# A change to a kernel

A Trainium2 kernel in Tile for eight cores. Each change is traced through the code before it is run; then its result is given, and at the end why.

## The inputs

From the reference program:

~~~python
D_MODEL = 2048
BATCH = 1
SEQ = 512
DEPTH = 1
CHUNK = 64
N_META = 16
D_RWKV = 1024
RWKV_HEAD = 64
N_RWKV_HEADS = D_RWKV // RWKV_HEAD
D_DECAY_LORA = 64
D_AAA_LORA = 64
D_CONV = 1024
CONV_GROUP = 64
CONV_WIDTH = 3
RMS_EPS = 1e-6
LNX_EPS = 64e-5
RW_COLS = 4 * D_RWKV + D_DECAY_LORA + D_AAA_LORA
CV_COLS = 4 * D_CONV
IN_COLS = RW_COLS + CV_COLS
D_MIX = D_RWKV + D_CONV
kernel_name = "hymba_rwkv7_shortconv_block"
_drawn_inputs = setup_float32
def setup_float32(seed: int = 0) -> dict:
    key = jax.random.key(0)
    ks = jax.random.split(key, 20)
    f32 = jnp.float32
    x = jax.random.normal(ks[0], (BATCH, SEQ, D_MODEL), f32)
    meta_tokens = jax.random.normal(ks[1], (N_META, D_MODEL), f32)
    norm_in_g = 1.0 + 0.05 * jax.random.normal(ks[2], (DEPTH, D_MODEL), f32)
    w_in = jax.random.normal(ks[3], (DEPTH, D_MODEL, IN_COLS), f32) * D_MODEL ** -0.5
    mu_shift = jax.random.uniform(ks[4], (DEPTH, RW_COLS), f32)
    w0 = jax.random.uniform(ks[5], (DEPTH, D_RWKV), f32, minval=-6.0, maxval=1.0)
    w_lora_up = jax.random.normal(ks[6], (DEPTH, D_DECAY_LORA, D_RWKV), f32) * D_DECAY_LORA ** -0.5
    a0 = 0.1 * jax.random.normal(ks[7], (DEPTH, D_RWKV), f32)
    a_lora_up = jax.random.normal(ks[8], (DEPTH, D_AAA_LORA, D_RWKV), f32) * D_AAA_LORA ** -0.5
    k_k = 0.85 + 0.05 * jax.random.normal(ks[9], (DEPTH, D_RWKV), f32)
    k_a = 1.0 + 0.05 * jax.random.normal(ks[10], (DEPTH, D_RWKV), f32)
    r_k = 0.1 * jax.random.normal(ks[11], (DEPTH, N_RWKV_HEADS, RWKV_HEAD), f32)
    lnx_g = 1.0 + 0.05 * jax.random.normal(ks[12], (DEPTH, D_RWKV), f32)
    lnx_b = 0.01 * jax.random.normal(ks[13], (DEPTH, D_RWKV), f32)
    conv_w = jax.random.normal(ks[14], (DEPTH, CONV_WIDTH, D_CONV), f32) * CONV_WIDTH ** -0.5
    w_out = jax.random.normal(ks[15], (DEPTH, D_MIX, D_MODEL), f32) * D_MIX ** -0.5
    norm_f_g = 1.0 + 0.05 * jax.random.normal(ks[16], (D_MODEL,), f32)
    return {"x": x, "meta_tokens": meta_tokens, "norm_in_g": norm_in_g, "w_in": w_in,
            "mu_shift": mu_shift, "w0": w0, "w_lora_up": w_lora_up, "a0": a0,
            "a_lora_up": a_lora_up, "k_k": k_k, "k_a": k_a, "r_k": r_k,
            "lnx_g": lnx_g, "lnx_b": lnx_b, "conv_w": conv_w, "w_out": w_out,
            "norm_f_g": norm_f_g}
def setup_float32(seed=0):
    import zlib
    import numpy as np
    out = dict(_drawn_inputs(seed))
    spreads = {}
    factors = {'w_lora_up': 3.754,
     'a0': 5.063,
     'k_k': 12.272,
     'k_a': 3.761,
     'lnx_g': 3.981,
     'lnx_b': 28.445}
    for name, (base, spread) in spreads.items():
        noise = np.random.default_rng([zlib.crc32(name.encode()), seed]).standard_normal(out[name].shape)
        drawn = base * np.exp(spread * noise) if base else spread * noise
        out[name] = __import__('jax').numpy.asarray(drawn.astype(out[name].dtype))
    for name, factor in factors.items():
        out[name] = (out[name] * factor).astype(out[name].dtype)
    return out
def setup_inputs():
    return {k: jnp.asarray(v).astype(jnp.bfloat16) for k, v in setup_float32(0).items()}
~~~

## The kernel

This version passes the check below. Parts that the changes do not touch are left out, as marked.

~~~python
import numpy as np
import ml_dtypes
from concourse import mybir
import concourse.bass as bass
from concourse.libnrt import PhysicalAddress, get_dma_mask_from_physical
SH = ("core_a", "core_b", "hbm")
GROUPS = [list(range(8))]
BF = mybir.dt.bfloat16
F32 = mybir.dt.float32
# ... lines 10 to 19 stand in the diff
    }
def _consts():
    c = {}
    i64 = np.zeros((128, 64)); cen = np.zeros((128, 64)); mn = np.zeros((128, 128)); mb = np.zeros((128, 64)); mi = np.zeros((128, 64))
    t = np.arange(64)
    for h in range(2):
        for s in range(64):
            p = 64 * h + s
            i64[p, s] = 1
            cen[p, :] = -1.0 / 64
            cen[p, s] += 1
            mn[p, :64] = -1.0 * (t < s); mn[p, 64:] = -1.0 * (s < t)
            mb[p] = s < t
            mi[p] = s <= t
    c["i64"] = i64; c["cen"] = cen; c["mn"] = mn; c["mb"] = mb; c["mi"] = mi
    bo = np.zeros((128, 128)); bo[:64, :64] = 1; bo[64:, 64:] = 1
    c["bones"] = bo; c["bmean"] = bo / 64
    off, cur = {}, 0
    for k, v in c.items():
# ... lines 39 to 54 stand in the diff
        pa = PhysicalAddress.from_phys(arm.pa.host_device_id * 8 + q, node_id=arm.node_id_4)
        if pa.to_logical() == node_base + r:
            return pa
def kernel(tc, ins, outs):
    nc = tc.nc
    V, S, P, T = nc.vector, nc.scalar, nc.gpsimd, nc.tensor
    pid = nc.partition_id()
    out = outs[0]
    x, meta, w_in = ins["x"][0], ins["meta_tokens"], ins["w_in"][0]
    cst, off = _consts()
    cdram = nc.inline_tensor(cst.astype(ml_dtypes.bfloat16), name="cst_tab")
    sdram = nc.inline_tensor(_select(), name="sel_tab")
    from contextlib import ExitStack
    with ExitStack() as es:
        sb = es.enter_context(tc.sbuf_pool(name="sb", bufs=1))
        wk = es.enter_context(tc.sbuf_pool(name="wk", bufs=2))
        pp = es.enter_context(tc.psum_pool(name="pp", bufs=2))
        pr = es.enter_context(tc.psum_pool(name="pr", bufs=1))
        es.enter_context(tc.manual_schedule(engines={mybir.EngineType.PE, mybir.EngineType.Activation, mybir.EngineType.DVE}))
        def tl(name, shape, dt=BF):
            return sb.tile(shape, dt, name=name)
        def pslot(name, shape, dt=F32):
            return pp.tile(shape, dt, name=name, tag="pp")
        def pbank(name, shape, tag, dt=F32):
            return pr.tile(shape, dt, name=name, tag=tag)
        def after(late, *early):
            for e in early:
                tc.add_manual_dep(late.ins, e.ins.name, mybir.DependencyInfo(mybir.DependencyClass.NoSync, mybir.DependencyReason.DATA), reason="order")
        LNEXP, EXPTANH = "natural_log_exp_and_others", "exp_and_others"
        def table(name, prev):
            i = S.preload_act_table_set(name)
            after(i, prev)
            return i
        S.preload_act_table_set(LNEXP)
# ... lines 89 to 99 stand in the diff
        C = {k: ct[:, o:o + n] for k, (o, n) in off.items()}
        dma = nc.sync.dma_start
# ... lines 102 to 108 stand in the diff
                wt[j] = wk.tile([128, 16, 128], BF, name=f"w_{j}", tag="w", bufs=5)
            if gate is not None:
                V.tensor_copy(wt[j][0:1, ks[0], 0:1], gate)
# ... lines 112 to 125 stand in the diff
        gdma(out=prow[9:10, :], in_=ins["r_k"][:].rearrange("a h n -> a (h n)"))
        gdma(out=prow[10:11, :], in_=ins["lnx_g"][:, :])
        gdma(out=prow[11:12, :], in_=ins["lnx_b"][:, :])
        gdma(out=prow[12:15, :], in_=ins["conv_w"][0])
        for j, nm in enumerate(["a0", "k_k", "k_a"]):
            gdma(out=prow[6 + j:7 + j, :], in_=ins[nm][:, :])
        lup = tl("lup", [128, 128])
        def late_loads():
            V.tensor_copy(ct[0:1, 0:1], zsb[0:1, 0:1])
            dma(out=ct[:], in_=cdram[:, :])
            loadw("r", zsb[0:1, 0:1], (0, 8))
            loadw("r", None, (8, 16))
            for j in ["gc", "g", "hc", "Cg", "Bg"]:
                loadw(j)
# ... lines 140 to 154 stand in the diff
            mix[b, hf] = tl(f"mix{b}{hf}", [128, 256])
# ... lines 156 to 164 stand in the diff
        epsb = tl("epsb", [128, 4], F32)
        V.memset(epsb[:, 0:1], 1e-6)
        V.memset(epsb[:, 1:2], 64e-5)
        V.memset(epsb[:, 2:3], 16.0 * float(np.log(2.0)))
        V.memset(epsb[:, 3:4], 2.0 ** -64)
        eps_in, eps_ln, b_kk, tiny = (epsb[:, j:j + 1] for j in range(4))
        smask = tl("smask", [128, L])
# ... lines 172 to 239 stand in the diff
                    return
                j, done = Fill.todo[0]
                if j == "Bg":
                    last(done)
                    continue
                if Fill.ps is None:
                    Fill.ps, Fill.k = pslot("psp", [128, 2, 512]), 0
# ... lines 247 to 277 stand in the diff
            V.scalar_tensor_tensor(p_[j][:, 16:L], in0=src[:, 1:513], scalar=mu1[:, mi:mi + 1], in1=t1[j][:, 16:L], op0=ALU.mult, op1=ALU.add)
        pad = {j: tl(f"pad_{j}", [128, 48 + L]) for j in ("v", "al", "be", "ka", "rho")}
        for j in ("v", "al", "be", "ka"):
            P.memset(pad[j][:, 0:48], 0.0)
        p_ = {j: tl(f"p_{j}", [128, L]) for j in ("k", "r", "g")}
        p_["v"] = pad["v"][:, 48:48 + L]
        kt, v_, r_, g_ = p_["k"], p_["v"], p_["r"], p_["g"]
        sq = tl("sq", [128, L]); rho = pad["rho"][:, 48:48 + L]; kp = tl("kp", [128, L]); rk1 = tl("rk1", [128, 512]); rr = tl("rr", [128, 512])
        tg = tl("tg", [128, 512]); sg = tl("sg", [128, 512])
        tgc = tl("tgc", [128, L]); sgc = tl("sgc", [128, L]); hc = tl("hc", [128, L]); u = tl("u", [128, L])
        marks = {}
        cc3 = [tl(f"cc{j}", [128, 512]) for j in range(3)]
        c1 = tl("c1", [128, 512]); c2 = tl("c2", [128, 512])
        def done_r(ps):
            Fill.late.append((lambda: shift0f("r", ps, 0), lambda: shift1f("r", ps, 0)))
            Fill.late.append((None, products))
        def products():
            V.tensor_tensor(rho[:, 16:L], in0=r_[:, 16:L], in1=Pb[:, 17:L + 1], op=ALU.mult)
            S.activation(rr[:], r_[:, 16:L], AF.Copy, scale=col(9))
            P.tensor_tensor(rk1[:], in0=rr[:], in1=kp[:, 16:L], op=ALU.mult)
        def done_g(ps):
            Fill.late.append((lambda: shift0f("g", ps, 3), lambda: shift1f("g", ps, 3)))
            Fill.late.append((None, gate0))
            Fill.late.append((None, gate))
        def gate0():
            marks["tg"] = S.activation(tg[:], g_[:, 16:L], AF.Tanh, scale=0.5)
        def gate():
            V.tensor_scalar(tg[:], tg[:], 0.5, 0.5, op0=ALU.mult, op1=ALU.add)
            V.tensor_tensor(sg[:], in0=tg[:], in1=g_[:, 16:L], op=ALU.mult)
        def flush():
            preflush()
            if Fill.late:
                post = Fill.late.pop(0)[1]
                Fill.pre = False
                post()
        def preflush():
            if Fill.late and not Fill.pre:
                Fill.pre = True
                if Fill.late[0][0]:
                    Fill.late[0][0]()
        def done_gc(ps):
            def tanh():
                after(S.activation(tgc[:, 16:L], ps, AF.Tanh, scale=0.5), pre4)
            def gated():
                V.scalar_tensor_tensor(sgc[:, 16:L], in0=tgc[:, 16:L], scalar=1.0, in1=ps, op0=ALU.add, op1=ALU.mult)
                last_loads()
            Fill.late += [(None, tanh), (None, gated)]
        def done_hc(ps):
            S.activation(hc[:, 14:L], ps, AF.Copy)
        def done_Cg(ps):
            for t0, t1 in ((14, 272), (272, L)):
                V.tensor_tensor(u[:, t0:t1], in0=hc[:, t0:t1], in1=ps[:, t0 - 14:t1 - 14], op=ALU.mult)
            for _ in conv(0):
                pass
        def conv(hf):
            o, t = slice(256 * hf, 256 * hf + 256), lambda d: slice(16 + 256 * hf - d, 272 + 256 * hf - d)
            S.activation(cc3[0][:, o], u[:, t(2)], AF.Copy, scale=cwh[:, 0:1])
            V.tensor_scalar(cc3[1][:, o], u[:, t(1)], cwh[:, 1:2], None, op0=ALU.mult)
            yield
            V.scalar_tensor_tensor(c1[:, o], in0=u[:, t(0)], scalar=cwh[:, 2:3], in1=cc3[1][:, o], op0=ALU.mult, op1=ALU.add)
            yield
# ... lines 339 to 349 stand in the diff
                norm2(1, c)
                for _ in c:
                    pass
        Fill.todo = [("r", done_r), ("gc", done_gc), ("g", done_g), ("hc", done_hc), ("Cg", done_Cg), ("Bg", done_Bg)]
        psk, psv = (pslot("psp", [128, 2, 512]) for _ in range(2))
# ... lines 355 to 361 stand in the diff
        mu1 = tl("mu1", [128, 5], F32)
        V.tensor_scalar(mu1[:], prm[:, 0:5], -1.0, 1.0, op0=ALU.mult, op1=ALU.add)
        hw = tl("hw", [128, 4], F32)
        V.tensor_scalar(hw[:], prm[:, 5:9], 0.5, None, op0=ALU.mult)
        ka1 = tl("ka1", [128, 1], F32)
        V.tensor_scalar(ka1[:], prm[:, 8:9], -0.5, 1.0, op0=ALU.mult, op1=ALU.add)
        kkh = tl("kkh", [128, 1], F32)
        V.tensor_scalar(kkh[:], prm[:, 7:8], 0.5, None, op0=ALU.mult)
        cwh = tl("cwh", [128, 3], F32)
        V.tensor_scalar(cwh[:], prm[:, 12:15], 0.5, None, op0=ALU.mult)
# ... lines 372 to 389 stand in the diff
        V.memset(Pb[:, 0:1], 1.0)
        kPe = tl("kPe", [128, L])
        aa = tl("aa", [128, L]); fk = tl("fk", [128, L]); kaP = tl("kaP", [128, L]); fkP = tl("fkP", [128, L])
        al, be, ka = (pad[j][:, 48:48 + L] for j in ("al", "be", "ka"))
        c5 = float(0.5 * np.exp(-0.5))
        span = ((0, 272), (272, L))
        pup = {}
        def lora(hf):
# ... lines 398 to 408 stand in the diff
            n2[hf] = pbank("n2", [128, span[hf][1] - span[hf][0]], ("a1", "b1")[hf])
            T.matmul(n2[hf][:], lhsT=bkk[:], rhs=sq[:, sl], start=True, stop=True)
        def kunit(hf):
            sl = slice(*span[hf])
            after(S.activation(n2s[:, sl], n2[hf][:], AF.Ln, scale=float(2.0 ** 32), bias=tiny), pre2)
            i = S.activation(ri[:, sl], n2s[:, sl], AF.Exp, scale=-0.5, bias=b_kk)
            V.scalar_tensor_tensor(kr[:, sl], in0=ri[:, sl], scalar=1e12, in1=kt[:, sl], op0=ALU.min, op1=ALU.mult)
            return i
        def decay0(hf, E):
            sl = slice(*span[hf])
            E.tensor_scalar(lw[:, sl], th[:, sl], -c5, -c5, op0=ALU.mult, op1=ALU.add)
        def decay1(hf):
            sl = slice(*span[hf])
            V.tensor_tensor_scan(cum[:, sl], smask[:, sl], lw[:, sl], 0.0, op0=ALU.mult, op1=ALU.add)
        def incontext(hf, E):
            sl = slice(*span[hf])
            E.tensor_scalar(aa[:, sl], tha[:, sl], kkh[:], kkh[:], op0=ALU.mult, op1=ALU.add)
            E.tensor_scalar(fk[:, sl], tha[:, sl], hw[:, 3:4], ka1[:], op0=ALU.mult, op1=ALU.add)
        def powers(hf):
            t0, t1 = span[hf]
            sl = slice(t0, t1)
            S.activation(Pb[:, 1 + t0:1 + t1], cum[:, sl], AF.Exp)
            S.activation(Pn[:, sl], cum[:, sl], AF.Exp, scale=-1.0)
            cs, c0, cn = (slice(16, 272, 64), 0, 5) if hf == 0 else (slice(272, L, 64), 5, 4)
            marks["exp"] = S.activation(PC[:, c0:c0 + cn], cum[:, 15 + 64 * c0:t1:64], AF.Exp)
            V.tensor_scalar(kPe[:, sl], Pb[:, sl], col(7), None, op0=ALU.mult)
            V.tensor_copy(kPe[:, cs], col(7).to_broadcast([128, 4]))
            E = (V, P)[hf]
            E.tensor_tensor(kaP[:, sl], in0=aa[:, sl], in1=Pn[:, sl], op=ALU.mult)
            E.tensor_tensor(fkP[:, sl], in0=fk[:, sl], in1=Pn[:, sl], op=ALU.mult)
        def rates(hf):
            sl = slice(*span[hf])
# ... lines 441 to 452 stand in the diff
        decay0(0, V)
        decay1(0)
        lora_tanh(0, 1)
        lora(1)
        lora_tanh(1, 0)
        pre2 = table(LNEXP, lora_tanh(1, 1))
        incontext(0, P)
# ... lines 460 to 466 stand in the diff
        shift0("v", vv, 2)
        decay1(1)
        shift1("v", vv, 2)
        for hf in range(2):
            kunit(hf)
            powers(hf)
            rates(hf)
        pre4 = table(EXPTANH, marks["exp"])
        fill(16)
        hs = lambda h, n: slice(64 * h, 64 * h + n)
        class Grp:
            def __init__(g, gi, t0, n, c, tags):
                g.eff = 64 if gi else 16
                g.gi, g.t0, g.n, g.c, g.tags = gi, t0, n, c, tags
                g.ci = {0: 0, 1: 1, 2: 5}[gi]
                g.steps = 3 if gi == 2 else n
                g.rows = [hs(0, c), hs(1, c)] if c < 64 else [slice(0, 128)]
                if gi:
                    g.GT = tl(f"GT_{gi}", [128, n, 128])
                    P.memset(g.GT[:], 0.0)
            def t(g, q):
                return slice(48 + g.t0 + q * g.c, 48 + g.t0 + (q + 1) * g.c)
            def ps(g, nm, shape, w):
                return pr.tile(shape, F32, name=nm, tag=g.tags[w])
            def sbt(g, nm, shape, bufs=1):
                return wk.tile(shape, BF, name=f"{nm}_{g.gi}", bufs=bufs)
            def each(g, fn):
                for q in range(g.n):
                    for h in range(2):
                        fn(q, hs(h, g.c), hs(h, 64))
            def inverse(g):
                n, c = g.n, g.c
                pN = g.ps("pN", [128, 2, n, c], 0)
                def f(q, o, ch):
                    T.matmul(pN[o, 0, q], lhsT=pad["al"][ch, g.t(q)], rhs=pad["be"][ch, g.t(q)], start=True, stop=True)
                    T.matmul(pN[o, 1, q], lhsT=pad["be"][ch, g.t(q)], rhs=pad["al"][ch, g.t(q)], start=True, stop=True)
                g.each(f)
                PQ = g.sbt("PQ", [128, 2, n, c], 2)
                mn = C["mn"].rearrange("p (a b) -> p a b", a=2)
                for rw in g.rows:
                    m = rw.stop - rw.start
                    V.tensor_tensor(PQ[rw], in0=pN[rw], in1=mn[rw, :, 0:c].unsqueeze(2).to_broadcast([m, 2, n, c]), op=ALU.mult)
                pB = g.ps("pB", [128, 512], 1)
                pb_ = pB[:, 0:n * c].rearrange("p (a b) -> p a b", a=n); pk = pB[:, 256:256 + n * 64].rearrange("p (a b) -> p a b", a=n)
                def f(q, o, ch):
                    T.matmul(pb_[o, q], lhsT=pad["ka"][ch, g.t(q)], rhs=pad["al"][ch, g.t(q)], start=True, stop=True)
                    T.matmul(pk[o, q], lhsT=pad["ka"][ch, g.t(q)], rhs=C["i64"][ch, :], start=True, stop=True)
                g.each(f)
                g.B3 = g.sbt("B3", [128, n, c])
                R = g.sbt("R", [128, n, c], 2)
                g.tr = g.sbt("tr", [128, 4, n, 64])
                for rw in g.rows:
                    S.activation(g.tr[rw, 2], pk[rw], AF.Copy)
                for rw in g.rows:
                    m = rw.stop - rw.start
                    V.tensor_tensor(g.B3[rw], in0=pb_[rw], in1=C["mb"][rw, 0:c].unsqueeze(1).to_broadcast([m, n, c]), op=ALU.mult)
                    V.tensor_tensor(R[rw], in0=PQ[rw, 1], in1=C["i64"][rw, 0:c].unsqueeze(1).to_broadcast([m, n, c]), op=ALU.add)
                yield
                def square(PQ, m_):
                    kk = 2 if 2 * m_ < g.eff else 1
                    pn = g.ps("pn", [128, 2, n, c], 0)
                    def f(q, o, ch):
                        T.matmul(pn[o, 0, q], lhsT=PQ[o, 1, q], rhs=PQ[o, 0, q], start=True, stop=True)
                        if kk == 2:
                            T.matmul(pn[o, 1, q], lhsT=PQ[o, 0, q], rhs=PQ[o, 1, q], start=True, stop=True)
                    g.each(f)
                    Pm = g.sbt("PQ", [128, 2, n, c], 2)
                    for rw in g.rows:
                        S.activation(Pm[rw, 0:kk], pn[rw, 0:kk], AF.Copy)
                    return Pm
                PQ = square(PQ, 2)
                p4 = g.ps("p4", [128, 2, n, 64], 1)
                for w, src in enumerate(["al", "be"]):
                    g.each(lambda q, o, ch: T.matmul(p4[o, w, q], lhsT=pad[src][ch, g.t(q)], rhs=C["i64"][ch, :], start=True, stop=True))
                for rw in g.rows:
                    S.activation(g.tr[rw, 0:2], p4[rw], AF.Copy)
                yield
                m_ = 2
                while m_ < g.eff:
                    Pn_ = square(PQ, 2 * m_) if 2 * m_ < g.eff else None
                    pR = g.ps("pR", [128, n, c], 1)
                    g.each(lambda q, o, ch: T.matmul(pR[o, q], lhsT=PQ[o, 0, q], rhs=R[o, q], start=True, stop=True))
                    Rn = g.sbt("R", [128, n, c], 2)
                    for rw in g.rows:
                        V.tensor_tensor(Rn[rw], in0=pR[rw], in1=R[rw], op=ALU.add)
                    R, PQ = Rn, Pn_
                    m_ *= 2
                    yield
                g.R = R
            def values(g):
                n, c = g.n, g.c
                tv = g.ps("tv", [128, n, 64], 1)
                g.each(lambda q, o, ch: T.matmul(tv[o, q], lhsT=pad["v"][ch, g.t(q)], rhs=C["cen"][ch, :], start=True, stop=True))
                for rw in g.rows:
                    S.activation(g.tr[rw, 3], tv[rw], AF.Copy)
# ... lines 562 to 564 left out
                g.each(lambda q, o, ch: T.matmul(lv[o, q], lhsT=g.B3[o, q], rhs=g.tr[o, 3, q], start=True, stop=True))
                for rw in g.rows:
                    S.activation(LV[rw], lv[rw], AF.Copy)
                yield
                pw = g.ps("pw", [128, 2, n, 64], 0)
                def f(q, o, ch):
                    T.matmul(pw[o, 0, q], lhsT=g.R[o, q], rhs=g.tr[o, 0, q], start=True, stop=True)
                    T.matmul(pw[o, 1, q], lhsT=g.R[o, q], rhs=LV[o, q], start=True, stop=True)
                g.each(f)
                g.WU = g.sbt("WU", [128, 2, n, 64])
                for rw in g.rows:
                    S.activation(g.WU[rw], pw[rw], AF.Copy, scale=-1.0)
                yield
                if g.gi:
                    pg = g.ps("pg", [128, n, 64], 1)
                    g.each(lambda q, o, ch: T.matmul(pg[ch, q], lhsT=g.WU[o, 0, q], rhs=g.tr[o, 1, q], start=True, stop=True))
                    for h in range(2):
                        ch = hs(h, 64)
                        V.tensor_tensor(g.GT[ch, :, ch], in0=pg[ch], in1=C["i64"][ch, :].unsqueeze(1).to_broadcast([64, n, 64]), op=ALU.add)
                g.pS = g.ps("pS", [128, n, 64], 0)
                def f(q, o, ch):
                    if q == g.steps:
                        return
                    T.matmul(g.pS[ch, q], lhsT=g.tr[o, 2, q], rhs=g.tr[o, 3, q], start=True, stop=False)
                    T.matmul(g.pS[ch, q], lhsT=g.tr[o, 1, q], rhs=g.WU[o, 1, q], start=False, stop=True)
                g.each(f)
                g.Dp = wk.tile([128, n, 64], F32, name=f"Dp_{g.gi}", bufs=1)
                V.tensor_tensor(g.Dp[:, 0:g.steps], in0=g.pS[:, 0:g.steps], in1=PC[:, g.ci:g.ci + g.steps].unsqueeze(2).to_broadcast([128, g.steps, 64]), op=ALU.mult)
                yield
            def step(g, q, Sp):
                Sn = tl(f"S{g.ci + q}", [128, 64])
                if Sp is None:
                    V.tensor_copy(Sn[:], g.Dp[:, q])
                else:
                    pc = g.ps("pc", [128, 64], 0)
                    T.matmul(pc[:], lhsT=g.GT[:, q], rhs=Sp[:], start=True, stop=True)
                    V.scalar_tensor_tensor(Sn[:], in0=pc[:], scalar=PC[:, g.ci + q:g.ci + q + 1], in1=g.Dp[:, q], op0=ALU.mult, op1=ALU.add)
                return Sn
            def outputs(g):
                n, c = g.n, g.c
                pX = g.ps("pX", [128, 2, n, c], 1)
                def f(q, o, ch):
                    T.matmul(pX[o, 0, q], lhsT=pad["ka"][ch, g.t(q)], rhs=pad["rho"][ch, g.t(q)], start=True, stop=True)
                    T.matmul(pX[o, 1, q], lhsT=pad["be"][ch, g.t(q)], rhs=pad["rho"][ch, g.t(q)], start=True, stop=True)
                g.each(f)
                X = g.sbt("X", [128, 2, n, c])
                V.tensor_tensor(X[:], in0=pX[:], in1=C["mi"].unsqueeze(1).unsqueeze(1).to_broadcast([128, 2, n, c]), op=ALU.mult)
                yield
                pq = g.ps("pq", [128, n, c], 1)
                def f(q, o, ch):
                    T.matmul(pq[ch, q], lhsT=g.WU[o, 0, q], rhs=X[o, 1, q], start=True, stop=True)
                g.each(f)
                Q = g.sbt("Q", [128, n, c])
                V.tensor_tensor(Q[:], in0=pq[:], in1=rho[:, g.t0:g.t0 + n * c].rearrange("p (a b) -> p a b", a=n), op=ALU.add)
                yield
                g.py = g.ps("py", [128, n, c], 1)
                for q in range(n):
                    for h in range(2):
                        o, ch = hs(h, c), hs(h, 64)
                        T.matmul(g.py[ch, q], lhsT=g.tr[o, 3, q], rhs=X[o, 0, q], start=True, stop=False)
                        T.matmul(g.py[ch, q], lhsT=g.WU[o, 1, q], rhs=X[o, 1, q], start=False, stop=False)
                        T.matmul(g.py[ch, q], lhsT=states[g.ci + q - 1][ch], rhs=Q[ch, q], start=False, stop=True)
                sl = slice(256 * g.gi - 256, 256 * g.gi)
                S.activation(ysq[:, sl], g.py[:].rearrange("p a b -> p (a b)"), AF.Square)
                yield
        g0 = Grp(0, -48, 1, 64, ("a2", "b2")); g1 = Grp(1, 16, 4, 64, ("a1", "b1")); g2 = Grp(2, 272, 4, 64, ("a2", "b2"))
# ... lines 631 to 634 left out
        def bonus():
            pbn = pbank("pbn", [128, 512], "b1")
            T.matmul(pbn[:], lhsT=C["bones"], rhs=rk1[:], start=True, stop=True)
            V.tensor_tensor(bon[:], in0=pbn[:], in1=v_[:, 16:L], op=ALU.mult)
        yn = [tl(f"yn{i}", [128, 256]) for i in range(2)]
        rsb = [tl(f"rsb{i}", [128, 256]) for i in range(2)]
        def norm0(hf):
            pv = pbank("pv", [128, 256], ("a1", "a2")[hf])
            T.matmul(pv[:], lhsT=C["bmean"], rhs=ysq[:, 256 * hf:256 * hf + 256], start=True, stop=True)
            return pv
        def norm1(hf, pv):
            rst = wk.tile([128, 256], F32, name="rst")
            after(S.activation(rst[:], pv[:], AF.Ln, bias=eps_ln), marks["pre3"])
            S.activation(rsb[hf][:], rst[:], AF.Exp, scale=-0.5)
        def norm2(hf, between=iter(())):
# ... lines 650 to 653 left out
            V.scalar_tensor_tensor(y[:], in0=y[:], scalar=col(10), in1=bon[:, sl], op0=ALU.mult, op1=ALU.add)
            next(between, None)
            V.scalar_tensor_tensor(mix["r", hf][:], in0=y[:], scalar=col(11), in1=sg[:, sl], op0=ALU.add, op1=ALU.mult)
            gather(("r", hf), ag["r", hf][:], mix["r", hf][:])
# ... lines 658 to 664 left out
        for rnd in range(11):
            if rnd > 1 and Fill.ready:
                preflush()
            Fill.ready = True
            if rnd == 10:
                states.append(g0.step(0, None))
# ... lines 671 to 674 left out
        step = lambda: states.append(None if not (g := (g1 if len(states) < 5 else g2)) else g.step(len(states) - g.ci, states[-1]))
# ... lines 676 to 698 left out
        while Fill.late:
# ... lines 700 to 710 left out
        po = [pbank(f"po{i}", [128, 256], ("a1", "b1", "a2", "b2")[i])[:] for i in range(4)]
        def oproj(b, i):
            for r in range(8):
                T.matmul(po[i], lhsT=ag[b, i // 2][:, r, 128 * (i % 2):128 * (i % 2) + 128], rhs=wo[:, r + (8 if b == "c" else 0), :],
                         start=b == "r" and r == 0, stop=b == "c" and r == 7)
        def send(i):
            hh = wk.tile([128, 256], F32, name="hh")
            V.tensor_tensor(hh[:], in0=po[i], in1=xres[:, i, :], op=ALU.add)
            V.tensor_tensor(gbB[i][:, 0, 0:256], in0=hh[:], in1=gf[:], op=ALU.mult)
            S.activation(junk[:, i % 2, 0:256], hh[:], AF.Square, scale=D ** -0.5, accum_out=gbF[i][:, 0, 128:129])
            for arm in tc.SwitchCoreId([mybir.EngineType.Pool], n=128):
                me = arm.logical % 8
                dst = _peer(arm, 0)
                if me:
                    cc.remote_dma(gb[i][:, me, :], gb[i][:, 0, :], remote_sem=sem[i], pid=dst.pnc, routing_id=dst.rid,
                                  dma_engine_mask=get_dma_mask_from_physical(arm.pa.phys, dst.phys))
                else:
                    tot = sum(bin(get_dma_mask_from_physical(_peer(arm, r).phys, dst.phys)).count("1") for r in range(1, 8))
                    cc.wait_entry_barrier(synchronizes=[gb[i][:]])
                    cc.wait_inc(sem[i], tot, acquire=[gb[i][:]])
        s8 = [tl(f"s8{i}", [128, 1], F32) for i in range(4)]
        def total(i):
            S.activation(junk[:, 0, 0:8], gbF[i][:, :, 128], AF.Copy, accum_out=s8[i][:])
            S.activation(s8[i][:], s8[i][:], AF.Ln, bias=eps_in)
            S.activation(s8[i][:], s8[i][:], AF.Exp, scale=-0.5)
        def finish(i):
            ot = wk.tile([128, 8, 256], BF, name="ot", bufs=4)
            cuts = ((0, 8), (0, 4, 8), (0, 4, 8), (0, 2, 5, 8))[i]
            parts = list(zip(cuts, cuts[1:]))
            for a, b in parts:
                V.tensor_scalar(ot[:, a:b], gbB[i][:, a:b, 0:256], s8[i][:], None, op0=ALU.mult)
            for arm in tc.SwitchCoreId([mybir.EngineType.SP], n=128):
                if arm.logical % 8 == 0:
                    for a, b in parts:
                        dma(out=out[0, 128 * i:128 * i + 128, 256 * a:256 * b], in_=ot[:, a:b].rearrange("p a b -> p (a b)"))
# ... lines 746 to 763 left out
~~~

## The check

Each version is built for the chip and then run in the instruction-level simulator with its race detector on. The run must end, and the outputs must be finite and agree with the reference within bounds. A version can fail by a data race, a semaphore race, a deadlock, NaN or inf, wrong values, a read of memory that it has not written, or a refusal by the build. The simulator fills memory that was never written with NaN and refuses most reads of bytes that still belong to an earlier tile. Tile gives a tile its slot at its first write; tiles of one tag take their slots in the order in which the code first writes them, while other ready work may be reordered; a deadlock over slots is found when the kernel is built.

## Change 1, to the kernel above

~~~diff
--- before.py
+++ after.py
@@ -10,10 +10,10 @@
 AF = mybir.ActivationFunctionType
 ALU = mybir.AluOpType
 L, NM, D = 528, 16, 2048
-HL = 264
+OWN = 64
 def input_shard_spec():
     return {
-        "w0": (None, SH), "a0": (None, SH), "k_k": (None, SH), "k_a": (None, SH),
+        "x": (None, SH, None), "w0": (None, SH), "a0": (None, SH), "k_k": (None, SH), "k_a": (None, SH),
         "r_k": (None, SH, None), "lnx_g": (None, SH), "lnx_b": (None, SH),
         "conv_w": (None, None, SH), "w_lora_up": (None, None, SH), "a_lora_up": (None, None, SH),
         "w_out": (None, None, SH), "norm_f_g": (SH,),
@@ -39,16 +39,10 @@
         off[k] = (cur, v.shape[1]); cur += v.shape[1]
     return np.concatenate(list(c.values()), 1), off
 def _select():
-    s = np.zeros((8, 83, 67 + 32 + 1))
-    for r in range(8):
-        for c in range(67):
-            if r:
-                s[r, c, c] = 1
-            elif c:
-                s[r, c - 17 if c >= 17 else 66 + c, c] = 1
-        s[r, :32, 67:99] = np.eye(32)
-    s = s.reshape(8 * 83, 100)
-    return np.concatenate([s.astype(ml_dtypes.bfloat16).view(np.uint16), s[:, :67].astype(np.float32).view(np.uint16)], 1)
+    s = np.zeros((80, 80))
+    for c in range(80):
+        s[c - 16 if c >= 16 else 64 + c, c] = 1
+    return np.concatenate([s.astype(ml_dtypes.bfloat16).view(np.uint16), s.astype(np.float32).view(np.uint16), np.zeros((80, 16), np.uint16)], 1)
 def _peer(arm, r):
     node_base = arm.logical - arm.logical % 8
     for q in range(8):
@@ -89,11 +83,12 @@
         warm = tl("warm", [128, 256])
         V.memset(warm[:], 1.0)
         pwm = pslot("pwm", [128, 2, 512])
-        for i in range(19):
+        for i in range(13):
             T.matmul(pwm[:, i % 2, 0:256], lhsT=warm[:, 0:128], rhs=warm[:], start=True, stop=True)
-        xm = tl("xm", [83, D])
-        seld = tl("seld", [83, 234], mybir.dt.uint16)
-        sel, selF = seld[:].bitcast(BF), seld[:].bitcast(F32)[:, 50:117]
+        xm = tl("xm", [80, D])
+        seld = tl("seld", [80, 256], mybir.dt.uint16)
+        sel, selF = seld[:].bitcast(BF)[:, 0:80], seld[:].bitcast(F32)[:, 40:120]
+        eye16 = sel[0:16, 16:32]
         prg = tl("prg", [16, 128])
         prow = tl("prow", [16, 128])
         ct = tl("ct", [128, cst.shape[1]])
@@ -102,7 +97,7 @@
         wv = w_in.rearrange("(k p) c -> p k c", p=128)
         colbase = {"r": 0, "k": 1024, "v": 2048, "g": 3072, "Bg": 4224, "Cg": 5248, "hc": 6272, "gc": 7296}
         wt = {}
-        mine = tl("mine", [128, 16, 66]); zsb = tl("zsb", [128, 66]); mz = tl("mz", [128, 16, 67])
+        mine = tl("mine", [128, 16, OWN]); zsb = tl("zsb", [128, 66]); hm = tl("hm", [128, 16, 80])
         wlo = tl("wlo", [128, 256]); aglo = tl("aglo", [128, 8, 256])
         def loadw(j, gate=None, ks=(0, 16)):
             if j not in wt:
@@ -112,14 +107,14 @@
             dma(out=wt[j][:, ks[0]:ks[1]], in_=wv[:, ks[0]:ks[1], bass.ds(pid * 128 + colbase[j], 128)])
         sdma, gdma = S.dma_start, P.dma_start
         V.memset(prow[:], 0.0)
-        before = nc.s_assert_within(pid * 66 - ((pid + 7) >> 3) * 17, 0, 445, skip_runtime_bounds_check_because="66 r - 17 for r in 1..7, 0 for r = 0")
-        dma(out=xm[0:67, :], in_=x[bass.ds(before, 67), :])
-        sdma(out=xm[67:83, :], in_=meta[:, :])
+        sdma(out=xm[0:OWN, :], in_=x[:, :])
+        sdma(out=xm[OWN:80, :], in_=meta[:, :])
+        sdma(out=seld[:], in_=sdram[:, :])
         sdma(out=prg[:], in_=ins["norm_in_g"][0].rearrange("(k c) -> k c", c=128))
-        sdma(out=seld[:], in_=sdram[bass.ds(nc.scalar.partition_id() * 83, 83), :])
         dma(out=wlo[:].rearrange("p (j c) -> p j c", j=2), in_=w_in[bass.ds(pid * 256, 256), 4096:4224].rearrange("(j p) c -> p j c", p=128))
-        loadw("k")
+        loadw("k", None, (0, 8))
         loadw("v", None, (0, 8))
+        loadw("k", None, (8, 12))
         dma(out=prow[0:4, :], in_=ins["mu_shift"][0, 0:4096].rearrange("(j c) -> j c", j=4)[:, bass.ds(pid * 128, 128)])
         gdma(out=prow[4:5, :], in_=ins["mu_shift"][:, 4096:4224])
         gdma(out=prow[5:6, :], in_=ins["w0"][:, :])
@@ -140,15 +135,17 @@
         def last_loads():
             V.tensor_copy(wo[0:1, 0, 0:1], sgc[0:1, 16:17])
             V.tensor_copy(gf[0:1, 0:1], sgc[0:1, 16:17])
-            V.tensor_copy(xres[0:1, 0, 0:1], sgc[0:1, 16:17])
-            dma(out=xres[:], in_=x.rearrange("(i p) c -> p i c", p=128)[:, :, bass.ds(pid * 256, 256)])
+            inc = cc.remote_dma_broadcast_einops(xa[:], xm[0:OWN, :], remote_sem=sem["x"], rearrange="R p (S f) -> S p R f")
+            cc.wait_inc(sem["x"], inc, acquire=[xa[:]])
             dma(out=gf[:], in_=ins["norm_f_g"][:].unsqueeze(0).to_broadcast([128, 256]))
             dma(out=wo[:], in_=ins["w_out"][0].rearrange("(k p) c -> p k c", p=128))
+            for h in range(2):
+                dma(out=xres[64 * h:64 * h + 64], in_=xa[:, h:8:2, :])
         wo = tl("wo", [128, 16, 256])
-        xres = tl("xres", [128, 4, 256])
+        xres = tl("xres", [128, 4, 256]); xa = tl("xa", [OWN, 8, 256])
         gf = tl("gf", [128, 256])
-        agh = [tl(f"agh{j}", [128, 8, 4, 66]) for j in range(4)]
-        agz = tl("agz", [128, 8, 66])
+        agh = [tl(f"agh{j}", [128, 8, 4, OWN]) for j in range(4)]
+        agz = tl("agz", [128, 9, 66])
         mix, ag = {}, {}
         MK = [("c", 0), ("c", 1), ("r", 0), ("r", 1)]
         for b, hf in MK:
@@ -156,9 +153,9 @@
             ag[b, hf] = tl(f"ag{b}{hf}", [128, 8, 256])
         gb = [tl(f"gb{i}", [128, 8, 258], mybir.dt.uint16) for i in range(4)]
         gbB, gbF = [t[:].bitcast(BF) for t in gb], [t[:].bitcast(F32) for t in gb]
-        cc = es.enter_context(tc.collective(replica_groups=GROUPS, sems=14,
-                                            shared_outs=[aglo[:]] + [t[:] for t in agh] + [agz[:]] + [ag[k][:] for k in MK] + [t[:] for t in gb]))
-        sem = dict(zip(["lo", "h0", "h1", "h2", "h3", "z"] + MK + [0, 1, 2, 3], cc.sems))
+        cc = es.enter_context(tc.collective(replica_groups=GROUPS, sems=15,
+                                            shared_outs=[aglo[:]] + [t[:] for t in agh] + [agz[:], xa[:]] + [ag[k][:] for k in MK] + [t[:] for t in gb]))
+        sem = dict(zip(["lo", "h0", "h1", "h2", "h3", "z", "x"] + MK + [0, 1, 2, 3], cc.sems))
         def gather(key, dst, src):
             inc = cc.remote_dma_broadcast_einops(dst, src, remote_sem=sem[key], repeat="R p f -> S p R f")
             cc.wait_inc(sem[key], inc, acquire=[dst])
@@ -172,68 +169,66 @@
         P.memset(smask[:], 1.0)
         P.memset(smask[:, 0:1], 0.0)
         P.memset(smask[:, 16:L:64], 0.0)
-        ss = tl("ss", [83, 2], F32)
+        ss = tl("ss", [80, 2], F32)
         junk = tl("junk", [128, 2, 256])
         SA = 1088
-        sqA = tl("sqA", [83, SA]); sqD = tl("sqD", [83, D - SA])
+        sqA = tl("sqA", [80, SA]); sqD = tl("sqD", [80, D - SA])
         S.activation(sqA[:], xm[:, 0:SA], AF.Square, accum_out=ss[:, 0:1])
         V.scalar_tensor_tensor(sqD[:], in0=xm[:, SA:D], scalar=1.0, in1=xm[:, SA:D], op0=ALU.mult, op1=ALU.mult, accum_out=ss[:, 1:2])
         psg = pbank("psg", [128, 16], "b2", BF)
-        T.transpose(psg[:], prg[:], sel[0:16, 67:83])
+        T.transpose(psg[:], prg[:], eye16)
         gin = tl("gin", [128, 16], F32)
         V.tensor_copy(gin[:], psg[:])
         pt = []
         for j in range(4):
-            pt.append(pr.tile([128, 4, 67], F32, name="xp", tag=["a1", "b1", "a2", "b2"][j]))
+            pt.append(pr.tile([128, 4, 80], F32, name="xp", tag=["a1", "b1", "a2", "b2"][j]))
             for kk in range(4):
                 k = 4 * j + kk
-                T.matmul(pt[j][:, kk], lhsT=xm[:, 128 * k:128 * k + 128], rhs=sel[:, 0:67], start=True, stop=True)
-        prs = pslot("prs", [128, 67])
+                T.matmul(pt[j][:, kk], lhsT=xm[:, 128 * k:128 * k + 128], rhs=sel, start=True, stop=True)
+        prs = pslot("prs", [128, 80])
         for a in range(2):
-            T.matmul(prs[:], lhsT=ss[:, a:a + 1].to_broadcast([83, 128]), rhs=selF, start=a == 0, stop=a == 1)
-        rsB = tl("rsB", [128, 67], F32)
+            T.matmul(prs[:], lhsT=ss[:, a:a + 1].to_broadcast([80, 128]), rhs=selF, start=a == 0, stop=a == 1)
+        rsB = tl("rsB", [128, 80], F32)
         S.activation(rsB[:], prs[:], AF.Ln, scale=1.0 / D, bias=eps_in)
         rs_i = S.activation(rsB[:], rsB[:], AF.Exp, scale=-0.5)
         pre1 = table(EXPTANH, rs_i)
-        xg = tl("xg", [128, 16, 67], F32)
+        sdma(out=lup[0:64, :], in_=ins["w_lora_up"][0])
+        sdma(out=lup[64:128, :], in_=ins["a_lora_up"][0])
+        xg = tl("xg", [128, 16, 80], F32)
         def gain(j):
-            V.tensor_tensor(xg[:, 4 * j:4 * j + 4], in0=pt[j][:], in1=gin[:, 4 * j:4 * j + 4].unsqueeze(2).to_broadcast([128, 4, 67]), op=ALU.mult)
+            V.tensor_tensor(xg[:, 4 * j:4 * j + 4], in0=pt[j][:], in1=gin[:, 4 * j:4 * j + 4].unsqueeze(2).to_broadcast([128, 4, 80]), op=ALU.mult)
         gain(0)
         gain(1)
         for j in range(4):
-            V.tensor_tensor(mine[:, 4 * j:4 * j + 4], in0=xg[:, 4 * j:4 * j + 4, 1:67], in1=rsB[:, 1:67].unsqueeze(1).to_broadcast([128, 4, 66]), op=ALU.mult)
+            V.tensor_tensor(mine[:, 4 * j:4 * j + 4], in0=xg[:, 4 * j:4 * j + 4, 16:80], in1=rsB[:, 16:80].unsqueeze(1).to_broadcast([128, 4, OWN]), op=ALU.mult)
             if 0 < j < 3:
                 gain(j + 1)
             gather(f"h{j}", agh[j][:].rearrange("p r k t -> p r (k t)"), mine[:, 4 * j:4 * j + 4].rearrange("p k t -> p (k t)"))
-            V.tensor_scalar(mz[:, 4 * j:4 * j + 4, 0], xg[:, 4 * j:4 * j + 4, 0], rsB[:, 0:1], None, op0=ALU.mult)
+            V.tensor_tensor(hm[:, 4 * j:4 * j + 4, 0:16], in0=xg[:, 4 * j:4 * j + 4, 0:16], in1=rsB[:, 0:16].unsqueeze(1).to_broadcast([128, 4, 16]), op=ALU.mult)
             if j == 1:
                 gather("lo", aglo[:], wlo[:])
-                gdma(out=lup[0:64, :], in_=ins["w_lora_up"][0])
-                gdma(out=lup[64:128, :], in_=ins["a_lora_up"][0])
         for j in range(4):
-            V.tensor_copy(mz[:, 4 * j:4 * j + 4, 1:67], mine[:, 4 * j:4 * j + 4])
+            V.tensor_copy(hm[:, 4 * j:4 * j + 4, 16:80], mine[:, 4 * j:4 * j + 4])
+        loadw("v", hm[0:1, 15, 16:17], (8, 12))
+        loadw("k", hm[0:1, 15, 16:17], (12, 16))
         for i in range(4):
             V.memset(gbF[i], 0.0)
-            if i == 1:
-                loadw("v", mz[0:1, 15, 1:2], (8, 16))
         pwm = pslot("pwm", [128, 2, 512])
-        for i in range(32):
+        for i in range(34):
             T.matmul(pwm[:, i % 2, 0:256], lhsT=warm[:, 0:128], rhs=warm[:], start=True, stop=True)
-        h2 = lambda ap: ap.rearrange("p (a b) -> p a b", a=2)
         class Fill:
             todo, ps, k, late, pre, ready = [], None, 0, [], False, True
         def steps(ps, j, ks):
             for k in ks:
-                for a in range(2):
-                    T.matmul(ps[:, a, 0:HL].rearrange("p (r t) -> p r t", r=4), lhsT=wt[j][:, k, :], rhs=agh[k // 4][:, 4 * a:4 * a + 4, k % 4, :],
-                             start=k == 0, stop=k == 15)
-        first = {"r": 15, "g": 15, "gc": 16, "hc": 14, "Cg": 14, "Bg": 16}
+                part(ps, j, k, 8)
+        first = {"k": 0, "v": 0, "r": 15, "g": 15, "gc": 16, "hc": 14, "Cg": 14, "Bg": 16}
         def part(ps, j, k, hi):
             s, st, sp = first[j], k == 0, k == 15
-            T.matmul(ps[:, 1, 0:66 * (hi - 1)].rearrange("p (r t) -> p r t", t=66), lhsT=wt[j][:, k, :], rhs=agh[k // 4][:, 1:hi, k % 4, :], start=st, stop=sp)
-            T.matmul(ps[:, 0, 512 - 66 + s:512], lhsT=wt[j][:, k, :], rhs=agh[k // 4][:, 0, k % 4, s:66], start=st, stop=sp)
-        def flat(ps, j, hi):
-            return ps.rearrange("p a b -> p (a b)")[:, 512 - 66 + first[j]:512 + 66 * (hi - 1)]
+            T.matmul(ps[:, 1, 0:OWN * hi].rearrange("p (r t) -> p r t", t=OWN), lhsT=wt[j][:, k, :], rhs=agh[k // 4][:, 0:hi, k % 4, :], start=st, stop=sp)
+            if s < 16:
+                T.matmul(ps[:, 0, 496 + s:512], lhsT=wt[j][:, k, :], rhs=hm[:, k, s:16], start=st, stop=sp)
+        def flat(ps, j):
+            return ps.rearrange("p a b -> p (a b)")[:, 496 + first[j]:1024]
         def fill(n):
             for _ in range(n):
                 if not Fill.todo:
@@ -247,31 +242,28 @@
                 part(Fill.ps, j, Fill.k, 8)
                 Fill.k += 1
                 if Fill.k == 16:
-                    ps, Fill.ps = flat(Fill.ps[:], j, 8), None
+                    ps, Fill.ps = flat(Fill.ps[:], j), None
                     Fill.todo.pop(0)
                     Fill.ready = False
                     done(ps)
         def last(done):
             if Fill.ps is None:
-                Fill.ps, Fill.k = [pslot("psp", [128, 2, 512]), pslot("psp", [128, 512])], 0
+                Fill.ps, Fill.k = [pslot("psp", [128, 512]) for _ in range(2)], 0
             a, k = divmod(Fill.k, 16)
-            if a == 0:
-                part(Fill.ps[0], "Bg", k, 5)
-            else:
-                T.matmul(Fill.ps[1][:, 0:198].rearrange("p (r t) -> p r t", t=66), lhsT=wt["Bg"][:, k, :], rhs=agh[k // 4][:, 5:8, k % 4, :],
-                         start=k == 0, stop=k == 15)
+            T.matmul(Fill.ps[a][:, 0:256].rearrange("p (r t) -> p r t", t=OWN), lhsT=wt["Bg"][:, k, :], rhs=agh[k // 4][:, 4 * a:4 * a + 4, k % 4, :],
+                     start=k == 0, stop=k == 15)
             Fill.k += 1
             if k == 15:
-                done(flat(Fill.ps[0][:], "Bg", 5) if a == 0 else Fill.ps, a)
+                done(Fill.ps[a][:, 0:256], a)
             if Fill.k == 32:
                 Fill.todo.pop(0)
         t1 = {j: tl(f"t1_{j}", [128, L + 2]) for j in ("k", "v", "r", "g")}
         for j in ("k", "v"):
             P.memset(t1[j][:, 0:1], 0.0)
         def shift0(j, src, mi):
-            return S.activation(h2(t1[j][:, 1:L + 1]), src, AF.Copy, scale=col(mi))
+            return S.activation(t1[j][:, 1:L + 1], src, AF.Copy, scale=col(mi))
         def shift1(j, src, mi):
-            V.scalar_tensor_tensor(h2(p_[j][:]), in0=src, scalar=mu1[:, mi:mi + 1], in1=h2(t1[j][:, 0:L]), op0=ALU.mult, op1=ALU.add)
+            V.scalar_tensor_tensor(p_[j][:], in0=src, scalar=mu1[:, mi:mi + 1], in1=t1[j][:, 0:L], op0=ALU.mult, op1=ALU.add)
         def shift0f(j, src, mi):
             S.activation(t1[j][:, 16:L + 1], src, AF.Copy, scale=col(mi))
         def shift1f(j, src, mi):
@@ -339,11 +331,7 @@
             V.tensor_tensor(c1[:, o], in0=c1[:, o], in1=cc3[0][:, o], op=ALU.add)
             V.tensor_tensor(c2[:, o], in0=c1[:, o], in1=sgc[:, t(0)], op=ALU.mult)
         def done_Bg(ps, a):
-            if a == 0:
-                V.tensor_tensor(mix["c", 0][:], in0=c2[:, 0:256], in1=ps[:, 0:256], op=ALU.mult)
-            else:
-                V.tensor_tensor(mix["c", 1][:, 0:58], in0=c2[:, 256:314], in1=flat(ps[0][:], "Bg", 5)[:, 256:314], op=ALU.mult)
-                V.tensor_tensor(mix["c", 1][:, 58:256], in0=c2[:, 314:512], in1=ps[1][:, 0:198], op=ALU.mult)
+            V.tensor_tensor(mix["c", a][:], in0=c2[:, 256 * a:256 * a + 256], in1=ps, op=ALU.mult)
             gather(("c", a), ag["c", a][:], mix["c", a][:])
             if a == 0:
                 c = conv(1)
@@ -355,7 +343,7 @@
         steps(psk, "k", range(0, 4))
         steps(psv, "v", range(0, 4))
         pst = pbank("pst", [128, 16], "b1", BF)
-        T.transpose(pst[:], prow[:], sel[0:16, 67:83])
+        T.transpose(pst[:], prow[:], eye16)
         prm = tl("prm", [128, 16], F32)
         V.tensor_copy(prm[:], pst[:])
         col = lambda j: prm[:, j:j + 1]
@@ -372,18 +360,25 @@
         bkk = tl("bkk", [128, 128]); kk2 = tl("kk2", [128, 1], F32)
         V.tensor_tensor(kk2[:], in0=prm[:, 7:8], in1=prm[:, 7:8], op=ALU.mult)
         steps(psk, "k", range(4, 8))
-        pz = pbank("pz", [128, 67], "a1")
+        pz = pbank("pz", [128, 80], "a1")
         for k in range(16):
-            T.matmul(pz[:], lhsT=aglo[:, k // 2, 128 * (k % 2):128 * (k % 2) + 128], rhs=mz[:, k], start=k == 0, stop=k == 15)
+            T.matmul(pz[:], lhsT=aglo[:, k // 2, 128 * (k % 2):128 * (k % 2) + 128], rhs=hm[:, k], start=k == 0, stop=k == 15)
         steps(psv, "v", range(4, 8))
-        tz = tl("tz", [128, 66])
-        S.activation(tz[:], pz[:, 0:66], AF.Copy, scale=col(4))
-        V.scalar_tensor_tensor(zsb[:], in0=pz[:, 1:67], scalar=mu1[:, 4:5], in1=tz[:], op0=ALU.mult, op1=ALU.add)
-        after(S.activation(zsb[0:64, :], zsb[0:64, :], AF.Tanh), pre1)
-        gather("z", agz[:], zsb[:])
+        tz = tl("tz", [128, 81])
+        V.memset(tz[:, 0:1], 0.0)
+        S.activation(tz[:, 1:81], pz[:], AF.Copy, scale=col(4))
+        V.scalar_tensor_tensor(zsb[:, 0:OWN], in0=pz[:, 16:80], scalar=mu1[:, 4:5], in1=tz[:, 16:80], op0=ALU.mult, op1=ALU.add)
+        V.tensor_scalar(zsb[:, 64:65], pz[:, 16:17], mu1[:, 4:5], None, op0=ALU.mult)
+        V.tensor_copy(zsb[:, 65:66], tz[:, 80:81])
+        after(S.activation(zsb[0:64, 0:OWN], zsb[0:64, 0:OWN], AF.Tanh), pre1)
+        gather("z", agz[:, 1:9], zsb[:])
+        V.scalar_tensor_tensor(agz[:, 0, 48:64], in0=pz[:, 0:16], scalar=mu1[:, 4:5], in1=tz[:, 0:16], op0=ALU.mult, op1=ALU.add)
+        V.tensor_copy(agz[:, 0, 65:66], tz[:, 16:17])
+        S.activation(agz[0:64, 0, 48:64], agz[0:64, 0, 48:64], AF.Tanh)
+        loadw("v", zsb[0:1, 0:1], (12, 16))
         late_loads()
-        steps(psk, "k", range(8, 14))
-        agzf = agz[:].rearrange("p r t -> p (r t)")
+        steps(psk, "k", range(8, 12))
+        steps(psv, "v", range(8, 12))
         th = tl("th", [128, L], F32); tha = tl("tha", [128, L])
         lw = tl("lw", [128, L], F32); cum = tl("cum", [128, L], F32)
         Pb = tl("Pb", [128, L + 2]); Pn = tl("Pn", [128, L]); PC = tl("PC", [128, 9], F32)
@@ -398,11 +393,13 @@
             t0, t1 = span[hf]
             for w, rows in enumerate((slice(0, 64), slice(64, 128))):
                 pup[hf, w] = pbank("pup", [128, t1 - t0], ("a1", "b1", "a2", "b2")[2 * hf + w])
-                T.matmul(pup[hf, w][:], lhsT=lup[rows, :], rhs=agzf[rows, t0:t1], start=True, stop=True)
+                if hf == 0:
+                    T.matmul(pup[hf, w][:, 0:16], lhsT=lup[rows, :], rhs=agz[rows, 0, 48:64], start=True, stop=True)
+                T.matmul(pup[hf, w][:, t1 - t0 - 256:t1 - t0].rearrange("p (r t) -> p r t", t=OWN), lhsT=lup[rows, :], rhs=agz[rows, 4 * hf + 1:4 * hf + 5, 0:OWN], start=True, stop=True)
         def lora_tanh(hf, w):
             return S.activation((th, tha)[w][:, slice(*span[hf])], pup[hf, w][:], AF.Tanh, scale=0.5, bias=hw[:, w:w + 1])
         ri = tl("ri", [128, L]); kr = tl("kr", [128, L])
-        n2s = tl("n2s", [128, L], F32)
+        n2s = th
         n2 = {}
         def knorm(hf):
             sl = slice(*span[hf])
@@ -441,12 +438,13 @@
             V.tensor_tensor(al[:, sl], in0=kr[:, sl], in1=kPe[:, sl], op=ALU.mult)
             V.tensor_tensor(be[:, sl], in0=kr[:, sl], in1=kaP[:, sl], op=ALU.mult)
             V.tensor_tensor(ka[:, sl], in0=kt[:, sl], in1=fkP[:, sl], op=ALU.mult)
-        steps(psk, "k", range(14, 16))
-        vk, vv = psk[:, :, 0:HL], psv[:, :, 0:HL]
+        steps(psk, "k", range(12, 16))
+        vk, vv = flat(psk[:], "k"), flat(psv[:], "v")
         shift0("k", vk, 1)
         shift1("k", vk, 1)
         V.tensor_tensor(sq[:], in0=kt[:], in1=kt[:], op=ALU.mult)
-        steps(psv, "v", range(8, 10))
+        V.tensor_tensor(agz[:, 1:9, 0], in0=agz[:, 1:9, 64], in1=agz[:, 0:8, 65], op=ALU.add)
+        after(S.activation(agz[0:64, 1:9, 0], agz[0:64, 1:9, 0], AF.Tanh), pre1)
         lora(0)
         V.tensor_scalar(bkk[:], C["bones"], kk2[:], None, op0=ALU.mult)
         lora_tanh(0, 0)
@@ -460,7 +458,7 @@
         decay0(1, P)
         incontext(1, P)
         P.tensor_tensor(kp[:], in0=kt[:], in1=fk[:], op=ALU.mult)
-        steps(psv, "v", range(10, 15))
+        steps(psv, "v", range(12, 15))
         knorm(0)
         knorm(1)
         steps(psv, "v", range(15, 16))
~~~

### Trace

1. Hunks in order.
- `HL` goes and `OWN = 64` comes; `x` is sharded on its token dim.
- `_select` becomes one 80x80 table.
- The warm-up drops to 13 matmuls; `xm`, `seld`, `sel`, `selF` change shape and `eye16` is new.
- `mine` shrinks to 64 tokens and `hm` replaces `mz`.
- `k` and `v` weights load in smaller pieces.
- `last_loads` sends `x` between cores into `xa`.
- `agh` is 64 wide, `agz` has nine slots, and the collective has 15 semaphores.
- The norm, `steps`, `part`, `flat`, `last`, `shift0`, `shift1` and `done_Bg` follow the new layout.
- The lora input gets a boundary repair inside `agz`, and `lora` reads it in pieces.
- `n2s = th`.

2. Selection table. Columns 0..15 take rows 64..79 and columns 16..79 take rows 0..63, while `xm` holds own tokens in 0:64 and meta in 64:80. The order is therefore meta, then own. Does `eye16 = sel[0:16, 16:32]` hold an identity? Column 16 has its 1 in row 0 and column 31 in row 15, so yes. Each row has 80 + 160 + 16 = 256 uint16, as `seld` has. `selF` is fp32 40:120, or uint16 80:240, exactly the fp32 part.

3. Norm. `pt[j]` takes 4*80*4 = 1280 bytes, inside one 2 KiB bank. The `prs` matmul has K = 80 on both operands, and both are fp32. `mine` takes columns 16:80 of `xg`. `hm` receives 0:16 from the tensor_tensor and 16:80 from the copy of `mine`, for j = 0..3, so all 16 k are filled before `loadw` reads `hm[0:1, 15, 16:17]` and before any matmul reads `hm`.

4. Weight pieces. `k` comes as (0,8), (8,12), (12,16). `v` comes as (0,8), (8,12), (12,16), the last before `late_loads`. Every k is loaded, and the steps read `k` 0-4, 4-8, 8-12, 12-16 and `v` 0-4, 4-8, 8-12, 12-15, 15-16. Tag `w` has 5 slots, first written k, v, r, gc, g; `hc` then needs the slot of `k`. Could that wait cut off a load that `k` or `v` needs? All their DMAs are written ahead of `late_loads`, so nothing they need sits behind `hc`.

5. Main projections. With `k`, s = 0: bank 1 gets columns 0:512 from eight ranks of 64, and bank 0 gets 496:512 from `hm[:, k, 0:16]`. Each bank holds one accumulation group with `start` at k = 0. The Trainium skill's PSUM page says `first_mm` clears the bits of the whole bank on the written quadrants; with one group per bank, nothing half-summed is cleared. `flat` yields 496:1024 = 528 columns, matching `t1[:, 1:L+1]` and `p_[j][:]`. For `r`, s = 15 gives 513 columns, as `t1[:, 16:L+1]` wants. For `hc`, 510:1024 = 514 = `hc[:, 14:L]`. For `gc`, s = 16 skips the bank 0 matmul and `flat` begins at 512, where bank 1 begins, so nothing unwritten is read.

6. `Bg`. `Fill.k` 0..15 fills `Fill.ps[0][:, 0:256]` from ranks 0:4; 16..31 fills the second tile from 4:8, with `start` again at k = 0. `done` gets 256 columns both times, multiplied by `c2[:, 256a:256a+256]`. The second half of `c2` comes from `conv(1)`, drained by `for _ in c` during the first `done`. The call at `Fill.k` 32 pops the entry.

7. Lora shift. `tz[:, c]` is mu times `pz[c-1]` with column 0 set to 0. Own token t gets (1-mu)*pz[16+t] + mu*pz[15+t], which is correct for t >= 1 on every core. At t = 0 only core 0 really has token 15 of meta before it. Is the rest repaired? Column 64 carries (1-mu)*pz[16] and column 65 mu*pz[79]; neither passes through the tanh, which covers `0:OWN`. After the gather, slot r+1 column 0 becomes its own column 64 plus slot r column 65. For r = 0 the latter is `tz[:, 16:17]`, mu times the last meta token. Tanh then covers rows 0:64 of that column only; rows 64:128 remain linear, as for other tokens. All arithmetic agrees.

8. Are all read bytes of `agz` written? Slot 0 has 48:64 and 65 written locally; its 0:48 and 64 are never written. The reads are `agz[rows, 0, 48:64]`, `agz[:, 0:8, 65]`, `agz[:, 1:9, 64]` and slots 1..8 columns 0:64. None touches the gap. `zsb` has 0:64, 64 and 65 all written before it is sent.

9. Could the local slot 0 writes race with peers' writes? A peer writes only `agz[:, 1:9]`; slot 0 ends at byte 132 where slot 1 begins, so the bytes are disjoint. The repair rewrites column 0 of slots 1..8, which peers wrote: `cc.wait_inc(sem[key], inc, acquire=[dst])` covers that dst and stands before the repair in the code. The lora matmuls come after both repair instructions.

10. `lora`: for hf = 0 the bank receives 0:16 and then 16:272, both start and stop. The second clears bits, not data, and nothing accumulates later. For hf = 1 the range is 0:256 from slots 5:9. Rows of `lup` and `agz` match. `lup` now comes on the ACT queue and covers both halves.

11. Tables. The new tanh calls stand on ACT, under manual schedule, between `pre1` and `pre2`; only Copy and Tanh lie between, so the tanh set is active. The slot 0 tanh has no `after`, yet it stands behind the `zsb` tanh, which has one.

12. `n2s = th`: does the Ln overwrite a live value? `th` is read by `decay0(0, V)` and `decay0(1, P)`, both written before the loop that calls `kunit`. One tile carries one name now, so the write-after-read is tracked.

13. Residual. `xm[0:OWN]` is split by destination S into 256 columns and lands as `xa[:, R, :]` on 64 partitions. `xres` rows 64h..64h+63, block i, need token block 2i+h, which `xa[:, h:8:2, :]` gives. `xm` is not written after its loads. The key list has 7 + 4 + 4 = 15 names for `sems=15`, and `xa` is among the shared outputs. The `xres` DMAs follow the acquire of `xa`. Does the Pool wait on `"x"` form a cycle? Every core sends before it waits, and of data the send needs only `xm`. How the einops helper takes `rearrange` without `repeat` is not printed.

14. Legality and space. The new VectorE operations take at most one PSUM input, and their two SBUF inputs start at partition 0. SBUF grows by about 3 KiB (`xa` 4096, `xg` 832, `hm` 416, less `n2s` 2112 and `agh` 512); the total cannot be formed. Removed names `HL`, `h2`, `agzf`, `mz` have no use left in the printed lines.

15. Weighing: no fault stands. The riskiest new access is the column 0 repair in `agz`, closed by the acquire on `agz[:, 1:9]` in `gather` and by the slot 0 write of column 65. What is left is the unseen `rearrange` form and the SBUF total. The forecast is a pass.

Verdict before the run: it passes the check (chance of passing: 82 in 100).

### Result

The version passed the check.

## Why change 1 passed

A near version deadlocked:

~~~text
concourse.bass_interp.DeadlockException: Deadlock detected!
Tile w_Cg_431 (needed by I-432, InstDMACopy from kernel.py::107) is waiting for a slot of tag 'w' of pool 'wk' (bufs=5); all of that tag's slots are held by w_g_427, w_gc_425, w_hc_429, w_r_421, w_v_150.
If the tiles on a line above must be live at the same time, raise bufs= for their tag or give some of them another tag.
Core 0, ins I-434, InstDMACopy from kernel.py::107 deadlocked waiting for instruction I-432, InstDMACopy from kernel.py::107 to start in instruction I-434
Core 0, ins I-436, InstDMACopy from kernel.py::107 deadlocked waiting for instruction I-434, InstDMACopy from kernel.py::107 to start in instruction I-436
[cut]
~~~

From that version to this one:

~~~diff
--- before.py
+++ after.py
@@ -376,6 +376,6 @@
         V.tensor_copy(agz[:, 0, 65:66], tz[:, 16:17])
         S.activation(agz[0:64, 0, 48:64], agz[0:64, 0, 48:64], AF.Tanh)
+        loadw("v", zsb[0:1, 0:1], (12, 16))
         late_loads()
-        loadw("v", zsb[0:1, 0:1], (12, 16))
         steps(psk, "k", range(8, 12))
         steps(psv, "v", range(8, 12))
~~~

The order in which the code writes the tiles of tag `w` is the fragile place. Tag `w` has `bufs=5`, and tiles of one tag are first written in code order: k, v, r, gc, g, then hc, Cg and Bg. `late_loads()` issues r through Bg, so hc waits for the slot of k, Cg for that of v and Bg for that of r.

Here `loadw("v", zsb[0:1, 0:1], (12, 16))` stands directly above `late_loads()`. Every piece of k and v is queued before any load that needs a slot back. The matmuls up to `steps(psv, "v", range(15, 16))` can finish and free the slot of v for Cg.

The near version placed that line below `late_loads()`. The message shows `w_Cg_431` waiting while g, gc, hc, r and `w_v_150` hold the five slots; k is gone and hc has its place. The v tile cannot be released before its last matmuls, and those need the piece queued behind Cg and Bg. I-434 waits for I-432 and I-436 for I-434; these are likely Bg and then that v piece, as the message does not name them.

The rule comes from the code and the message. The build found the cycle, so that version gives no program.

On a chip. No chip run of this version is shown, and a pass in the simulator leaves that open.

The trace in hindsight. The forecast was right. Step 4 decided it: five slots counted as k, v, r, gc, g, and "All their DMAs are written ahead of `late_loads`", which is exactly the line order whose reversal deadlocked. Its DMA pieces and step ranges recount correctly.

Step 13 is false in "the Pool wait on `"x"`": `cc.wait_inc` by default executes nothing and holds no engine; later accesses to `xa` wait for the count.

Step 15 ranked the `agz` repair as the riskiest access, though the near version broke at the place in step 4.

Steps 13 and 14 left open the `rearrange` form and the SBUF total; the build and the run settle both. Step 4 rests on printed lines alone.

To carry over. When a load into a rotating tag is split into pieces, check that the last piece for each held tile is written in the code before the first load of that tag which waits for that tile's slot. Where the tiles are released in first-write order, as k, v and r are here, count the slots in that order to find that load.
